# A change to a kernel

A Trainium2 kernel in raw Bass for eight cores. Each change is traced through the code before it is run; then its result is given, and at the end why.

## The inputs

From the reference program:

~~~python
D_MODEL = 1024
BATCH = 32
SEQ = 2048
DEPTH = 1
D_MIX = D_MODEL
D_CONV = D_MIX // 2
D_ATT = D_MIX - D_CONV
N_ATT_HEADS = 8
HEAD_DIM = D_ATT // N_ATT_HEADS
CONV_WIDTH = 31
CONV_PAD = CONV_WIDTH // 2
DILATED_PATTERNS = ((128, 1), (512, 4), (2048, 16))
D_IN = 2 * D_CONV + 3 * D_ATT
D_FF = -(-8 * D_MODEL // (3 * 256)) * 256
N_MOD = 6
EPS = 1e-6
NEG_INF = -1e30
def setup_inputs(seed: int = 0) -> dict:
    key = jax.random.key(seed)
    ks = jax.random.split(key, 18)
    f32 = jnp.float32
    nrm = lambda k, shape, s: jax.random.normal(k, shape, f32) * s
    gain = lambda k, shape: 1.0 + 0.02 * jax.random.normal(k, shape, f32)
    return {
        "x": jax.random.normal(ks[0], (BATCH, SEQ, D_MODEL), f32),
        "c": jax.random.normal(ks[1], (BATCH, D_MODEL), f32),
        "w_ada": nrm(ks[2], (DEPTH, D_MODEL, N_MOD * D_MODEL), D_MODEL ** -0.5),
        "b_ada": nrm(ks[3], (DEPTH, N_MOD * D_MODEL), 0.02),
        "g_mix": gain(ks[4], (DEPTH, D_MODEL)),
        "w_in": nrm(ks[5], (DEPTH, D_MODEL, D_IN), D_MODEL ** -0.5),
        "w_dw": nrm(ks[6], (DEPTH, CONV_WIDTH, D_CONV), CONV_WIDTH ** -0.5),
        "b_dw": nrm(ks[7], (DEPTH, D_CONV), 0.02),
        "g_conv_ln": gain(ks[8], (DEPTH, D_CONV)),
        "b_conv_ln": nrm(ks[9], (DEPTH, D_CONV), 0.02),
        "g_q": gain(ks[10], (DEPTH, HEAD_DIM)),
        "g_k": gain(ks[11], (DEPTH, HEAD_DIM)),
        "w_out": nrm(ks[12], (DEPTH, D_MIX, D_MODEL), D_MIX ** -0.5),
        "g_ffn": gain(ks[13], (DEPTH, D_MODEL)),
        "w_gate": nrm(ks[14], (DEPTH, D_MODEL, D_FF), D_MODEL ** -0.5),
        "w_up": nrm(ks[15], (DEPTH, D_MODEL, D_FF), D_MODEL ** -0.5),
        "w_down": nrm(ks[16], (DEPTH, D_FF, D_MODEL), D_FF ** -0.5),
    }
~~~

## The kernel

This version passes the check below. Parts that the changes do not touch are left out, as marked.

~~~python
import numpy as np
from collections import namedtuple
from contextlib import ExitStack
import concourse.bass as bass
import concourse.mybir as mybir
from concourse.bass_utils import run_bass_kernel_spmd
F32 = mybir.dt.float32
BF16 = mybir.dt.bfloat16
AF = mybir.ActivationFunctionType
ALU = mybir.AluOpType
AX = mybir.AxisListType
NB = 4
S = 2048
D = 1024
NTOK = NB * S
DFF = 2816
NFF = DFF // 128
EPS = 1e-6
PATTERNS = (1, 4, 16)
NT = S // 128
# ... lines 21 to 26 stand in the diff
        self.held = {}
    def wait_ge(self, sem, value):
        if value > self.held.get(id(sem), 0):
            self.raw.wait_ge(sem, value)
            self.held[id(sem)] = value
def attention_steps(half):
    steps = []
    for i in range(2):
        steps.append((2, 512, [(2 * half + i, 0, 128, 0)]))
    for i in range(4):
        jobs = []
# ... lines 38 to 52 left out
def build_nc():
# ... lines 54 to 62 left out
    taps = din("taps", [128, 3072])
# ... lines 64 to 86 left out
    with ExitStack() as es:
        sems = {}
        for name in ("p_ada p_hT p_in p_qkT p_qk p_pv p_ut p_cv p_yT p_O p_h2 p_gu p_dn "
                     "a_sc a_sq a_hT a_sqq a_v a_sg a_exp a_nrm a_ut a_z a_yc a_yT "
                     "a_fsq a_frs a_h2 a_gu a_fc "
                     "v_const v_gq v_ada v_mod v_t1 v_red v_q v_k v_u v_qkT v_K4 v_K1 v_ev v_y v_cv v_bn v_mv v_rm v_res "
                     "v_fmod v_frr v_ft1 v_act v_fm "
                     "g_const g_ones g_rr1 g_rr g_hb g_rq1 g_rq g_qb g_toep g_halo g_rs1 g_rs2 g_rs3 g_rs g_ln1 g_ln "
                     "g_fhb g_fg g_fo "
                     "d_const d_cT d_gq d_gqk d_same d_taps d_mod d_gm d_gqb d_bdw d_V16 d_wob d_wo d_lnp d_gate d_wsc d_fc "
# ... lines 97 to 101 left out
        T = namedtuple("Sems", list(sems))(**sems)
        pp = es.enter_context(nc.psum_tensor("pp", [128, 8, 512], F32))
        def ptv(slot):
            return pp[:, slot, :].bitcast(BF16)
        base = 16512
        def at(name, off, shape, dt):
            return nc.alloc_sbuf_tensor_at("s_" + name, shape, dt, offset=base + off)
# ... lines 109 to 114 left out
        same_sb = at("same_sb", 7680, [128, 8], F32)
        half_sb = at("half_sb", 7712, [128, 16], F32)
        modm = at("modm", 7776, [128, 2, D], F32)
        A0 = 15968
        w_in_sb = at("w_in_sb", A0, [128, 8, 2560], BF16)
        QK0 = A0 + 40960
        QKT = at("QKT", QK0, [128, 8, S], BF16)
        w_out_sb = at("w_out_sb", QK0 + 16384, [128, 8, D], BF16)
        U0 = QK0 + 32768
        Us = at("Us", U0, [128, 64, 16, 8], BF16)
        gln = at("gln", U0, [128, 512], F32)
# ... lines 126 to 134 stand in the diff
        UT = at("UT", V0 + 14336, [128, 2, 4, 130], BF16)
        T0 = V0 + 16640
        toep = at("toep", T0, [128, 64, 3, 128], BF16)
        wa = [at(f"wa{i}", T0 + 8192 * i, [128, 8, 512], BF16) for i in range(5)]
        bch = [at(f"bch{i}", T0 + 40960 + 2048 * i, [NB, 512], F32) for i in range(2)]
        mch = [at(f"mch{i}", T0 + 45056 + 2048 * i, [NB, 512], F32) for i in range(2)]
        R0 = T0 + 49152
        identf = at("identf", R0, [128, 128], F32)
        distf = at("distf", R0 + 512, [128, 640], F32)
        gq_bc = at("gq_bc", R0 + 4096, [128, 512], F32)
        gk_bc = at("gk_bc", R0 + 6144, [128, 512], F32)
        cT_sb = at("cT_sb", R0 + 8192, [128, 8, NB], F32)
        sc = at("sc", R0 + 40960 - 64, [128, 8, NB], BF16)
        t1 = at("t1", R0, [128, D], F32)
        gmix = at("gmix", R0, [128, D], F32)
        hbs = [at(f"hb{i}", R0 + 4096 + 2048 * i, [128, D], BF16) for i in range(2)]
        hTs = [at(f"hT{i}", R0 + 8192 + 2048 * i, [128, 8, 128], BF16) for i in range(3)]
        junk = at("junk", R0 + 14336, [128, D], BF16)
        sqq = at("sqq", R0 + 16384, [128, 1024], F32)
        tqs = [at(f"tq{i}", R0 + 20480 + 2048 * i, [128, 512], F32) for i in range(2)]
        qkbs = [at(f"qkb{i}", R0 + 24576 + 2048 * i, [128, 1024], BF16) for i in range(2)]
        sgs = at("sgs", R0 + 28672, [128, 512], F32)
        xt = [at(f"xt{i}", R0 + (30720, 34816)[i], [128, D], F32) for i in range(2)]
        V4s = [at(f"V4{i}", R0 + 6144 * i, [128, 4, 4, 192], BF16) for i in range(2)]
# ... lines 159 to 166 stand in the diff
        wg = at("wg", A0, [128, 8, DFF], BF16)
        wu = at("wu", A0 + 45056, [128, 8, DFF], BF16)
        wd = at("wd", A0 + 90112, [128, NFF, D], BF16)
        F0 = A0 + 135168
        x1b = [at(f"x1b{i}", F0 + 8192 * i, [128, 2, D], F32) for i in range(2)]
        junkB = at("junkB", F0 + 16384, [128, D], BF16)
        t1B = at("t1B", F0 + 18432, [128, D], F32)
        hbB = [at(f"hbB{i}", F0 + 22528 + 2048 * i, [128, D], BF16) for i in range(2)]
        h2T = [at(f"h2T{i}", F0 + 26624 + 4096 * i, [128, 8, 256], BF16) for i in range(2)]
        sgB = [at(f"sgB{i}", F0 + 34816 + 1024 * i, [128, 256], F32) for i in range(2)]
        actT = [at(f"actT{i}", F0 + 36864 + 512 * i, [128, 256], BF16) for i in range(4)]
# ... lines 178 to 180 left out
        QKTv = QKT[:].rearrange("p c (a w u) -> p c a w u", a=4, u=128)
        QKTs = QKT[:].rearrange("p c (s u) -> p c s u", u=128)
# ... lines 183 to 185 left out
        STEPS = [attention_steps(0), attention_steps(1)]
        def setup_over(q):
            q.wait_ge(T.v_const, 3)
            q.wait_ge(T.a_sc, 1)
            q.wait_ge(T.d_gqk, 16)
        def a1_over(q, b):
            n = (b + 1) * NT
            q.wait_ge(T.p_in, 5 * n)
            q.wait_ge(T.p_qkT, n)
            q.wait_ge(T.v_qkT, n)
            q.wait_ge(T.v_u, n)
# ... lines 197 to 203 stand in the diff
            q.wait_ge(T.v_res, 2 * n)
            for s in range(2):
                q.wait_ge(T.d_st[s], 16 * (n // 2))
        def pe_program():
            q = Queue(nc.tensor)
            e = nc.tensor
            def mm(o, l, r, st, sp):
                return e.matmul(o, lhsT=l, rhs=r, start=st, stop=sp, skip_group_check=True)
            def ada(c):
                q.wait_ge(T.a_sc, 1)
                q.wait_ge(T.d_wa[c % 5], 16 * (c // 5 + 1))
# ... lines 215 to 217 left out
                for kk in range(8):
                    i = mm(pp[0:NB, bank, :], sc[:, kk, :], wa[c % 5][:, kk, :], kk == 0, kk == 7)
# ... lines 220 to 228 left out
            def s3(g):
                hT = hTs[g % 3]
                q.wait_ge(T.a_hT, g + 1)
                for n, (col, bank, free) in enumerate(((1024, 6, T.v_q), (1536, 7, T.v_k), (2048, 0, T.a_v),
# ... lines 233 to 235 left out
                    for kk in range(8):
                        i = mm(pp[:, bank, :], hT[:, kk, :], w_in_sb[:, kk, col:col + 512], kk == 0, kk == 7)
# ... lines 238 to 246 left out
            def qk(b, hp, hf, t):
                G = (b * 8 + hp * 2 + hf) * 10 + t
                p, width, jobs = STEPS[hf][t]
                for hh in range(2):
                    q.wait_ge(T.a_exp, 2 * (G - 2) + hh + 1)
                if p == 1:
                    q.wait_ge(T.v_K4, 4 * (b * 4 + hp + 1))
                if p == 0:
                    q.wait_ge(T.v_K1, b * 4 + hp + 1)
                for hh in range(2):
                    bank = 4 + 2 * (G % 2) + hh
                    rows = slice(64 * hh, 64 * hh + 64)
                    for (key, lo, hi, col) in jobs:
                        if p == 2:
                            for w in range(4):
                                s = key * 4 + w
                                mm(pp[:, bank, w * 128:(w + 1) * 128], QKTs[rows, 4 + hp, s, :], QKTs[rows, hp, s, :],
                                   w == 0, False)
                        elif p == 1:
                            a, j = key
                            mm(pp[:, bank, col:col + 4 * (hi - lo)], K4c[rows, a, j, :, :].rearrange("p w u -> p (w u)"),
                               QKTv[rows, hp, a, :, lo:hi], col == 0, False)
                        else:
                            mm(pp[:, bank, col:col + 8 * (hi - lo)], K1c[rows, key, :, :].rearrange("p s u -> p (s u)"),
                               QKTs[rows, hp, 8 * hf:8 * hf + 8, lo:hi], col == 0, False)
                for hh in range(2):
                    bank = 4 + 2 * (G % 2) + hh
                    slope = cI[:, 2 * p - (2 * hp + hh) + 7, :]
                    if p == 2:
                        i = mm(pp[:, bank, :], slope, Ab[:, 0:128].unsqueeze(1).broadcast_to([128, 4, 128]), False, True)
                    for (key, lo, hi, col) in jobs:
                        if p == 1:
                            z = lo - (32 * key[1] - 16)
                            i = mm(pp[:, bank, col:col + 4 * (hi - lo)], slope, Ab4[:, :, z:z + hi - lo], False, True)
                        elif p == 0:
                            z = lo - (8 * key - 4)
                            i = mm(pp[:, bank, col:col + 8 * (hi - lo)], slope,
                                   Ab1[:, 8 * hf:8 * hf + 8, z:z + hi - lo], False, True)
                    i.then_inc(T.p_qk, 1)
            def pv(b, hp, hf, t):
                un = b * 8 + hp * 2 + hf
                G = un * 10 + t
                p, width, jobs = STEPS[hf][t]
                sl = hp % 2
# ... lines 291 to 297 stand in the diff
                    else:
                        q.wait_ge((T.d_V1, T.d_V4)[p][sl], 256 * (2 * b + hp // 2 + 1))
                    P = PT[(2 * G + hh) % 4]
                    for (key, lo, hi, col) in jobs:
                        n = hi - lo
                        if p == 2:
                            for w in range(4):
                                i = mm(pp[:, 2 * hh + t, w * 128:(w + 1) * 128],
                                       V16[:, 4 * key + w, 64 * hh:64 * hh + 128], P[:, w * 128:(w + 1) * 128], w == 0, False)
                        elif p == 1:
                            a, j = key
                            o = pp[:, 2 * hh + a - 2 * hf, :].rearrange("p (w u) -> p w u", u=128)[:, :, lo:hi]
                            l = V4s[sl][:, a, j, 64 * hh:64 * hh + 128]
                            i = mm(o, l, P[:, col:col + 4 * n].rearrange("p (w u) -> p w u", w=4), False, False)
                        else:
                            for a in range(2):
                                o = pp[:, 2 * hh + a, :].rearrange("p (w u) -> p w u", u=128)[:, :, lo:hi]
                                l = V1s[sl][:, key, 64 * hh:64 * hh + 128]
                                c0 = col + 4 * a * n
                                i = mm(o, l, P[:, c0:c0 + 4 * n].rearrange("p (w u) -> p w u", w=4), False, t == 9)
# ... lines 318 to 325 left out
            def conv(b, k):
                K = b * 16 + k
                q.wait_ge(T.a_ut, K + 1)
                q.wait_ge(T.g_halo, 2 * (b + 1))
                q.wait_ge(T.g_toep, 8)
                q.wait_ge(T.v_cv, K - 1)
                for i4 in range(4):
                    for s in range(3):
                        i = mm(pp[:, 6 + k % 2, i4 * 128:(i4 + 1) * 128], UT[:, k % 2, i4, s:s + 128],
                               toep[:, 4 * k + i4, s, :], s == 0, s == 2)
                i.then_inc(T.p_cv, 1)
# ... lines 337 to 346 stand in the diff
                q.wait_ge(T.a_yc, g + 1)
                q.wait_ge(T.a_yT, g - 1)
                for c in range(4):
                    ins = e.transpose(out=ptv(4 + i % 2)[:, c * 128:(c + 1) * 128], in_=yc[i % 2][:, c * 128:(c + 1) * 128],
                                      identity=ident[:])
                ins.then_inc(T.p_yT, 1)
            def project_conv(b, i):
                g = b * NT + i
# ... lines 355 to 361 stand in the diff
                ada(c)
            for b in range(NB):
                if b == 0:
                    q.wait_ge(T.v_ada, 4)
                else:
                    q.wait_ge(T.v_res, 2 * b * NT)
                    q.wait_ge(T.a_yT, b * NT)
                for it in range(NT + 3):
                    if 0 <= it - 1 < NT:
                        s2(b * NT + it - 1)
# ... lines 372 to 379 left out
                units = [(hp, hf, t) for hp in range(4) for hf in range(2) for t in range(10)]
                qk(b, *units[0])
                for n in range(80):
                    if n + 1 < 80:
                        qk(b, *units[n + 1])
                    pv(b, *units[n])
                ut(b, 0)
                for k in range(16):
                    if k + 1 < 16:
                        ut(b, k + 1)
                    conv(b, k)
                a2_over(q, b)
# ... lines 392 to 401 stand in the diff
                q.wait_ge(T.a_h2, 2 * blk + t)
                for kk in range(8):
                    i = e.transpose(out=ptv(7)[:, kk * 128:(kk + 1) * 128], in_=hbB[t][:, kk * 128:(kk + 1) * 128],
                                    identity=ident[:])
                i.then_inc(T.p_h2, 1)
            def gate_up(J):
                blk, j = divmod(J, NFF)
                xs = blk % 2
                q.wait_ge(T.a_h2, 2 * blk + 2)
                q.wait_ge(T.d_wff[j // 4], 48)
                q.wait_ge(T.v_act, J - 2)
                bank = 4 + J % 3
                for kk in range(8):
                    mm(pp[:, bank, 0:256], wg[:, kk, j * 128:(j + 1) * 128], h2T[xs][:, kk, :], kk == 0, kk == 7)
                for kk in range(8):
                    i = mm(pp[:, bank, 256:512], wu[:, kk, j * 128:(j + 1) * 128], h2T[xs][:, kk, :], kk == 0, kk == 7)
                i.then_inc(T.p_gu, 1)
            def down(J):
                blk, j = divmod(J, NFF)
                q.wait_ge(T.v_act, J + 1)
                for t in range(2):
                    for n in range(2):
                        if j == 0:
                            q.wait_ge((T.v_fm, T.a_fc)[t], 2 * (blk - 1) + n + 1)
                        i = mm(pp[:, 2 * t + n, :], actT[J % 4][:, t * 128:(t + 1) * 128],
# ... lines 427 to 438 left out
        def act_program():
# ... lines 440 to 455 left out
            def s3(g):
                i = g % NT
                q.wait_ge(T.v_red, g)
                for n in range(2):
                    q.wait_ge(T.p_in, 5 * g + n + 1)
                    e.activation(out=sqq[:, n * 512:(n + 1) * 512], in_=pp[:, 6 + n, :],
# ... lines 462 to 464 left out
                e.activation(out=v_sb[g % 2][:].rearrange("p a (t e) -> p a t e", e=64)[:, :, 0:3:2, :],
                             in_=pp[:, 0, :].rearrange("p (a t e) -> p a t e", t=2, e=64), func=AF.Copy)
                e.activation(out=V16[:, SLOT[i], :].rearrange("p (t e) -> p t e", e=64)[:, 0:3:2, :],
                             in_=pp[:, 0, 0:128].rearrange("p (t e) -> p t e", e=64), func=AF.Copy).then_inc(T.a_v, 1)
                q.wait_ge(T.p_in, 5 * g + 4)
                q.wait_ge(T.v_u, g)
                e.activation(out=sgs[:], in_=pp[:, 1, :], func=AF.Sigmoid).then_inc(T.a_sg, 1)
            def exp(G, width):
                for hh in range(2):
                    q.wait_ge(T.p_qk, 2 * G + hh + 1)
                    q.wait_ge(T.p_pv, 2 * (G - 2) + hh + 1)
# ... lines 476 to 485 stand in the diff
                q.wait_ge(T.p_cv, K - 1)
                e.activation(out=UT[:, k % 2, :, 1:129], in_=ptv(4 + k % 2)[:, 0:512].rearrange("p (i u) -> p i u", u=128),
                             func=AF.Copy).then_inc(T.a_ut, 1)
            def z(b, i):
                g = b * NT + i
                q.wait_ge(T.g_rs, 4 * b + i // 4 + 1)
                q.wait_ge(T.a_yc, g - 1)
                e.activation(out=zt[i % 2][:], in_=cv[:, i, :], func=AF.Identity, scale=small[:, 128 + i:129 + i],
                             bias=small[:, 144 + i:145 + i]).then_inc(T.a_z, 1)
            def silu(b, i):
# ... lines 496 to 499 left out
            def yT(b, i):
                g = b * NT + i
                q.wait_ge(T.p_yT, g + 1)
                q.wait_ge(T.p_O, 2 * (g - 1))
                e.activation(out=ycT[i % 2][:], in_=ptv(4 + i % 2)[:, 0:512].rearrange("p (c t) -> p c t", t=128),
                             func=AF.Copy).then_inc(T.a_yT, 1)
            for b in range(NB):
# ... lines 507 to 512 left out
                for it in range(NT + 2):
                    if 0 <= it - 1 < NT:
                        s2(b * NT + it - 1)
                    if it < NT:
                        s1(b * NT + it)
                    if 0 <= it - 2 < NT:
                        s3(b * NT + it - 2)
                a1_over(q, b)
                for un in range(8):
                    for t in range(10):
                        exp((b * 8 + un) * 10 + t, STEPS[un % 2][t][1])
                        if t == 3 and un > 0:
                            norm(b * 8 + un - 1)
                q.wait_ge(T.p_pv, 160 * (b + 1))
                ut(b, 0)
                ut(b, 1)
                norm(b * 8 + 7)
                for k in range(2, 16):
                    ut(b, k)
                a2_over(q, b)
                z(b, 0)
                z(b, 1)
                for i in range(NT):
                    silu(b, i)
                    if i + 2 < NT:
                        z(b, i + 2)
                    yT(b, i)
            def square(blk, t):
# ... lines 541 to 545 left out
            def roots(blk):
                q.wait_ge(T.a_fsq, 2 * blk + 2)
                q.wait_ge(T.v_frr, blk)
                e.activation(out=small[:, 58:60], in_=small[:, 56:58], func=AF.Sqrt,
                             scale=1.0 / D, bias=EPS).then_inc(T.a_frs, 2)
# ... lines 551 to 555 left out
            def empty(blk):
                for n in range(2):
                    q.wait_ge(T.p_dn, (blk + 1) * NFF)
                    q.wait_ge(T.d_o[1], 16 * blk)
                    e.activation(out=ot[1][:, n * 512:(n + 1) * 512], in_=pp[:, 2 + n, :],
# ... lines 561 to 567 left out
            for J in range(NBLK * NFF):
# ... lines 569 to 571 left out
                e.activation(out=sgB[J % 2][:], in_=pp[:, 4 + J % 3, 0:256], func=AF.Silu).then_inc(T.a_gu, 1)
# ... lines 573 to 581 left out
        def dve_program():
# ... lines 583 to 587 left out
            e.tensor_tensor(out=gq_bc[:], in0=gq_bc[:], in1=gk_bc[:], op=ALU.mult).then_inc(T.v_gq, 1)
            q.wait_ge(T.v_gq, 1)
            e.tensor_scalar(out=gq_bc[:], in0=gq_bc[:], scalar1=0.125, scalar2=None, op0=ALU.mult).then_inc(T.v_gq, 1)
            for ee in range(12):
                e.tensor_scalar(out=cI[:, ee, :], in0=identf[:], scalar1=-(2.0 ** (ee - 8)), scalar2=None,
                                op0=ALU.mult)
            q.wait_ge(T.d_const, 16)
            e.tensor_copy(out=Ab[:], in_=distf[:]).then_inc(T.v_const, 2)
            def ada(c):
# ... lines 597 to 601 left out
                e.tensor_tensor(out=mch[s][:], in0=pp[0:NB, bank, :], in1=bch[s][:], op=ALU.add).then_inc(T.v_ada, 1)
            def modulation(b):
                q.wait_ge(T.d_mod, 16 * (b + 1))
                q.wait_ge(T.d_gm, 16 * (b + 1))
                e.scalar_tensor_tensor(out=modm[:, 1, :], in0=modm[:, 1, :], scalar=1.0, in1=gmix[:], op0=ALU.add,
                                       op1=ALU.mult).then_inc(T.v_mod, 1)
            def s1(g):
# ... lines 609 to 612 left out
                e.scalar_tensor_tensor(out=t1[:], in0=xt[s][:], scalar=small[:, 4 + s:5 + s], in1=modm[:, 1, :],
                                       op0=ALU.mult, op1=ALU.mult).then_inc(T.v_t1, 1)
            def s3(g):
# ... lines 616 to 622 left out
                e.tensor_tensor(out=Us[:, :, i, :], in0=pp[:, 2, :].rearrange("p (k c) -> p k c", c=8),
                                in1=sgs[:].rearrange("p (k c) -> p k c", c=8), op=ALU.mult).then_inc(T.v_u, 1)
            def s3b(g):
# ... lines 626 to 628 left out
                e.tensor_tensor(out=tqs[s][:].rearrange("p (h e) -> p h e", e=64),
                                in0=pp[:, 6, :].rearrange("p (h e) -> p h e", e=64),
                                in1=small[:, 48:56].unsqueeze(2).broadcast_to([128, 8, 64]),
                                op=ALU.mult).then_inc(T.v_q, 1)
                q.wait_ge(T.p_qkT, g - 1)
                e.tensor_tensor(out=qkbs[s][:, 512:1024].rearrange("p (h e) -> p h e", e=64),
                                in0=pp[:, 7, :].rearrange("p (h e) -> p h e", e=64),
                                in1=small[:, 56:64].unsqueeze(2).broadcast_to([128, 8, 64]),
                                op=ALU.mult).then_inc(T.v_k, 1)
            def s4(g):
                s = SLOT[g % NT]
                q.wait_ge(T.p_qkT, g + 1)
                e.tensor_copy(out=QKTs[:, :, s, :], in_=ptv(5).rearrange("p (c t) -> p c t", t=128)).then_inc(T.v_qkT, 1)
            def fill4(b, hp):
                q.wait_ge(T.p_qk, 2 * ((b * 8 + 2 * hp - 1) * 10 + 6) if hp > 0 else 0)
                for a in range(4):
                    e.tensor_copy(out=K4c[:, a, :, :, :], in_=QKTv[:, 4 + hp, a, :, :].rearrange("p w (j u) -> p j w u", u=32)
                                  ).then_inc(T.v_K4, 1)
            def fill1(b, hp):
                q.wait_ge(T.p_qk, 20 * (b * 8 + 2 * hp))
                e.tensor_copy(out=K1c[:], in_=QKTs[:, 4 + hp, :, :].rearrange("p s (j u) -> p j s u", u=8)
# ... lines 650 to 668 stand in the diff
                q.wait_ge(T.d_bdw, 16 * (b + 1))
                e.tensor_tensor(out=cvv[:, k], in0=pp[:, 6 + k % 2, :].rearrange("p (i r c) -> p i r c", r=16, c=8),
                                in1=bdw[:, k * 32:(k + 1) * 32].rearrange("p (i c) -> p i c", c=8).unsqueeze(2)
                                .broadcast_to([128, 4, 16, 8]), op=ALU.add).then_inc(T.v_cv, 1)
            def moments(b, i):
                g = b * NT + i
                q.wait_ge(T.v_cv, 16 * (b + 1))
                q.wait_ge(T.v_mv, g - 1)
                e.bn_stats(out=small[:, 64 + 6 * (i % 2):70 + 6 * (i % 2)], in_=cv[:, i, :]).then_inc(T.v_bn, 1)
                q.wait_ge(T.v_bn, g + 1)
                q.wait_ge(T.g_rs, 4 * b)
                e.bn_aggr(out=small[:, 80 + 2 * i:82 + 2 * i],
                          in_=small[:, 64 + 6 * (i % 2):70 + 6 * (i % 2)]).then_inc(T.v_mv, 1)
            def residual(b, i):
# ... lines 683 to 689 stand in the diff
                    e.tensor_tensor(out=ps, in0=ps, in1=gateA[:, cs], op=ALU.mult).then_inc(T.v_rm, 1)
                    q.wait_ge(T.v_rm, 2 * g + n + 1)
                    q.wait_ge(T.d_x2[s], 16 * (g // 2 + 1))
                    e.tensor_tensor(out=xt2[s][:, cs], in0=ps, in1=xt2[s][:, cs], op=ALU.add).then_inc(T.v_res, 1)
            for c in range(4):
                ada(c)
            for b in range(NB):
                if b == 0:
                    setup_over(q)
                else:
                    a3_over(q, b - 1)
# ... lines 701 to 716 left out
                for un in range(b * 8, b * 8 + 8):
                    hp = un % 8 // 2
                    if un % 2 == 1 and hp < 3:
                        fill4(b, hp + 1)
                    evacuate(un)
                    if un % 2 == 1 and hp < 3:
                        fill1(b, hp + 1)
                    if un < b * 8 + 7:
                        attended(un)
# ... lines 726 to 734 left out
            def modulation_f(bb):
                q.wait_ge(T.d_mod, 16 * (NB + bb + 1))
                q.wait_ge(T.d_fc, 16)
                e.scalar_tensor_tensor(out=modm[:, 1, :], in0=modm[:, 1, :], scalar=1.0, in1=gffn_bc[:], op0=ALU.add,
                                       op1=ALU.mult).then_inc(T.v_fmod, 1)
            def prologue(blk):
# ... lines 741 to 745 left out
                for t in range(2):
                    q.wait_ge(T.g_fhb, 2 * blk + t)
                    e.scalar_tensor_tensor(out=t1B[:], in0=x1b[blk % 2][:, t, :], scalar=small[:, 60 + t:61 + t],
                                           in1=modm[:, 1, :], op0=ALU.mult, op1=ALU.mult).then_inc(T.v_ft1, 1)
# ... lines 750 to 752 left out
            def empty(blk):
                for n in range(2):
# ... lines 755 to 757 left out
                    e.tensor_tensor(out=ot[0][:, n * 512:(n + 1) * 512], in0=pp[:, n, :],
                                    in1=gateF[:, n * 512:(n + 1) * 512], op=ALU.mult).then_inc(T.v_fm, 1)
            for J in range(NBLK * NFF):
# ... lines 761 to 763 left out
                e.tensor_tensor(out=actT[J % 4][:], in0=pp[:, 4 + J % 3, 256:512], in1=sgB[J % 2][:],
                                op=ALU.mult).then_inc(T.v_act, 1)
# ... lines 766 to 772 left out
        def pool_program():
# ... lines 774 to 792 left out
            def root(g):
# ... lines 794 to 796 left out
                e.tensor_scalar(out=small[:, 2 + s:3 + s], in0=small[:, s:s + 1], scalar1=1.0 / D, scalar2=EPS,
                                op0=ALU.mult, op1=ALU.add).then_inc(T.g_rr1, 1)
# ... lines 799 to 803 left out
            def shift(g):
                q.wait_ge(T.v_t1, g + 1)
                q.wait_ge(T.p_hT, g - 1)
                e.tensor_tensor(out=hbs[g % 2][:], in0=t1[:], in1=modm[:, 0, :], op=ALU.add).then_inc(T.g_hb, 1)
            def roots(g):
                q.wait_ge(T.v_red, g + 1)
                q.wait_ge(T.g_rq, g)
                e.tensor_scalar(out=small[:, 32:48], in0=small[:, 16:32], scalar1=1.0 / 64, scalar2=EPS,
                                op0=ALU.mult, op1=ALU.add).then_inc(T.g_rq1, 1)
                q.wait_ge(T.g_rq1, g + 1)
                q.wait_ge(T.v_k, g)
                e.tensor_tensor(out=small[:, 48:64], in0=small[:, 32:48], in1=half_sb[:], op=ALU.pow
                                ).then_inc(T.g_rq, 1)
            def gain(g):
                q.wait_ge(T.v_q, g + 1)
                q.wait_ge(T.p_qkT, g - 1)
                q.wait_ge(T.d_gqb, 16 * (g // NT + 1))
                e.tensor_tensor(out=qkbs[g % 2][:, 0:512], in0=tqs[g % 2][:], in1=gqb[:], op=ALU.mult
                                ).then_inc(T.g_qb, 1)
            def ones():
                for s in range(2):
                    e.memset(v_sb[s][:, :, 64:128], 1.0).then_inc(T.g_ones, 1)
# ... lines 826 to 836 stand in the diff
                i.then_inc(T.g_toep, 1)
            def precast(n):
                if n < 2:
                    c0 = n * 1408
                    e.dma_start(out=wgb[:, c0:c0 + 1408], in_=w_gate[:, c0:c0 + 1408]).then_inc(T.d_wsc, 16)
                elif n < 4:
                    c0 = (n - 2) * 1408
                    e.dma_start(out=wub[:, c0:c0 + 1408], in_=w_up[:, c0:c0 + 1408]).then_inc(T.d_wsc, 16)
                else:
                    r0 = (n - 4) * 704
                    e.dma_start(out=wdb[r0:r0 + 704, :], in_=w_down[r0:r0 + 704, :]).then_inc(T.d_wsc, 16)
            def group(b, n):
# ... lines 849 to 854 left out
                e.tensor_scalar(out=va, in0=mv[:, :, 1], scalar1=1.0, scalar2=EPS, op0=ALU.mult, op1=ALU.add
# ... lines 856 to 859 left out
                e.tensor_tensor(out=nm, in0=mv[:, :, 0], in1=rs, op=ALU.mult).then_inc(T.g_rs3, 1)
                q.wait_ge(T.g_rs3, N + 1)
                e.tensor_scalar(out=nm, in0=nm, scalar1=-1.0, scalar2=None, op0=ALU.mult).then_inc(T.g_rs, 1)
            def affine(b, i):
                g = b * NT + i
                q.wait_ge(T.a_z, g + 1)
                q.wait_ge(T.d_lnp, 32 * (b + 1))
                e.tensor_tensor(out=zt[i % 2][:], in0=zt[i % 2][:], in1=gln[:], op=ALU.mult).then_inc(T.g_ln1, 1)
                q.wait_ge(T.g_ln1, g + 1)
                e.tensor_tensor(out=zt[i % 2][:], in0=zt[i % 2][:], in1=bln[:], op=ALU.add).then_inc(T.g_ln, 1)
            for b in range(NB):
                if b == 0:
                    setup_over(q)
                else:
                    a3_over(q, b - 1)
                ones()
# ... lines 876 to 889 stand in the diff
                if b == 0:
                    for n in range(8):
                        expand(n)
# ... lines 893 to 901 stand in the diff
                        affine(b, i)
            def prologue(blk):
                for t in range(2):
                    F = 2 * blk + t
                    q.wait_ge(T.v_ft1, F + 1)
                    q.wait_ge(T.p_h2, F - 1)
                    e.tensor_tensor(out=hbB[t][:], in0=t1B[:], in1=modm[:, 0, :], op=ALU.add).then_inc(T.g_fhb, 1)
            def finish(blk):
                q.wait_ge(T.v_fm, 2 * blk + 2)
                e.tensor_tensor(out=ot[0][:], in0=ot[0][:], in1=x1b[blk % 2][:, 0, :], op=ALU.add).then_inc(T.g_fo, 1)
                q.wait_ge(T.a_fc, 2 * blk + 2)
                q.wait_ge(T.d_gateF, 16 * (blk // 8 + 1))
                e.tensor_tensor(out=ot[1][:], in0=ot[1][:], in1=gateF[:], op=ALU.mult).then_inc(T.g_fg, 1)
# ... lines 915 to 924 left out
        def sp_program():
# ... lines 926 to 946 left out
            def store_v(g):
# ... lines 948 to 950 left out
                e.dma_start(out=vscr[g // NT % 2, SLOT[i] * 128:(SLOT[i] + 1) * 128, :],
                            in_=v_sb[g % 2][:].rearrange("p a e -> p (a e)")).then_inc(T.d_vout[g % 2], 16)
            def load_V16(b, hp):
                q.wait_ge(T.p_pv, 2 * ((b * 8 + 2 * hp - 1) * 10 + 2))
                e.dma_start(out=V16[:], in_=vscr[b % 2, :, hp * 192:(hp + 1) * 192].rearrange("(s u) e -> u s e", u=128)
                            ).then_inc(T.d_V16, 16)
            def load_V(b, hp):
                sl = hp % 2
                if hp >= 2:
                    q.wait_ge(T.p_pv, 20 * (b * 8 + 2 * (hp - 1)))
                src = vscr[b % 2, :, hp * 192:(hp + 1) * 192]
                v4 = src.rearrange("(a w j u) e -> a w u j e", a=4, w=4, u=32)
                for a in range(4):
                    for w in range(4):
                        e.dma_start(out=V4s[sl][w * 32:(w + 1) * 32, a, :, :], in_=v4[a, w]).then_inc(T.d_V4[sl], 16)
                v1 = src.rearrange("(s j u) e -> j s u e", s=16, u=8)
# ... lines 967 to 974 stand in the diff
                q.wait_ge(T.d_st[s], 16 * (g // 2))
                e.dma_start(out=xt2[s][:], in_=x_r[g // NT, g % NT]).then_inc(T.d_x2[s], 16)
            def store_x1(g):
                s = g % 2
                q.wait_ge(T.v_res, 2 * g + 2)
                e.dma_start(out=x1_r[g // NT, g % NT], in_=xt2[s][:]).then_inc(T.d_st[s], 16)
            def load_mod(b, which):
                m0 = which * 3 * D
                e.dma_start(out=modm[:].rearrange("p a n -> p (a n)"),
                            in_=mod_s[b:b + 1, m0:m0 + 2 * D].partition_broadcast(128)).then_inc(T.d_mod, 16)
# ... lines 985 to 991 left out
            for b in range(NB):
# ... lines 993 to 1005 left out
                    if 2 <= it + 1 < NT:
                        load_x(b * NT + it + 1)
                    if it >= 2:
                        store_v(b * NT + it - 2)
                    if b == 0 and 6 <= it < 14:
                        store_mod(it - 2)
                        if it < 12:
                            bias(it)
                a1_over(q, b)
                for s in range(2):
# ... lines 1016 to 1028 stand in the diff
                q.wait_ge(T.p_pv, 160 * (b + 1))
                load_x2(b * NT)
                load_x2(b * NT + 1)
# ... lines 1032 to 1038 stand in the diff
                e.dma_start(out=gateA[:], in_=mod_s[b:b + 1, 2 * D:3 * D].partition_broadcast(128)
                            ).then_inc(T.d_gate, 16)
                for i in range(NT):
                    store_x1(b * NT + i)
                    if i + 2 < NT:
                        load_x2(b * NT + i + 2)
            def load_gate_f(b):
                e.dma_start(out=gateF[:], in_=mod_s[b:b + 1, 5 * D:6 * D].partition_broadcast(128)
                            ).then_inc(T.d_gateF, 16)
            a3_over(q, NB - 1)
            e.dma_start(out=gffn_bc[:], in_=g_ffn[0:1, :].partition_broadcast(128)).then_inc(T.d_fc, 16)
# ... lines 1050 to 1058 left out
            for g in range(NG):
                j0 = g * 4
                j1 = min(NFF, j0 + 4)
                cs = slice(j0 * 128, j1 * 128)
                e.dma_start(out=wg[:, :, cs], in_=wgb[:, cs].rearrange("(k p) n -> p k n", p=128)
                            ).then_inc(T.d_wff[g], 16)
                e.dma_start(out=wu[:, :, cs], in_=wub[:, cs].rearrange("(k p) n -> p k n", p=128)
                            ).then_inc(T.d_wff[g], 16)
                e.dma_start(out=wd[:, j0:j1, :], in_=wdb[cs, :].rearrange("(j p) n -> p j n", p=128)
# ... lines 1068 to 1115 left out
def kernel(x, c, w_ada, b_ada, g_mix, w_in, w_dw, b_dw, g_conv_ln, b_conv_ln, g_q, g_k, w_out, g_ffn,
# ... lines 1117 to 1126 left out
    shared = {
        "w_ada": f(w_ada[0]), "b_ada": f(b_ada[0]).reshape(1, -1), "g_mix": f(g_mix[0]).reshape(1, -1),
        "w_in": f(w_in[0]), "taps": _taps(f(w_dw[0])),
# ... lines 1130 to 1145 left out
~~~

## The check

Each version is built for the chip and then run in the instruction-level simulator with its race detector on. The run must end, and the outputs must be finite and agree with the reference within bounds. A version can fail by a data race, a semaphore race, a deadlock, NaN or inf, wrong values, a read of memory that it has not written, or a refusal by the build. The simulator fills memory that was never written with NaN and refuses most reads of bytes that still belong to an earlier tile.

## Change 1, to the kernel above

~~~diff
--- before.py
+++ after.py
@@ -21,6 +21,7 @@
 NBLK = NTOK // 256
 NG = 6
 SLOT = [4 * (r % 4) + r // 4 for r in range(NT)]
+PO = (0, 2, 6)
 class Queue:
     def __init__(self, raw):
         self.raw = raw
@@ -126,9 +127,10 @@
         bln = at("bln", U0 + 2048, [128, 512], F32)
         V0 = U0 + 16384
         v_sb = [at(f"v_sb{i}", V0 + 1536 * i, [128, 4, 192], BF16) for i in range(2)]
-        V16 = at("V16", V0 + 3072, [128, 16, 192], BF16)
-        taps_sb = at("taps_sb", V0 + 9216, [128, 16, 3, 16], F32)
-        K4c = at("K4c", V0 + 12288, [128, 4, 4, 4, 32], BF16)
+        lz = at("lz", V0, [128, 1024], F32)
+        V16 = at("V16", V0 + 4096, [128, 16, 192], BF16)
+        K4c = at("K4c", V0 + 10240, [128, 4, 4, 4, 32], BF16)
+        taps_sb = at("taps_sb", V0 + 14336, [128, 8, 3, 16], F32)
         xt2 = [at(f"xt2{i}", V0 + 4096 * i, [128, D], F32) for i in range(2)]
         zt = [at(f"zt{i}", V0 + 8192 + 2048 * i, [128, 512], F32) for i in range(2)]
         yc = [at(f"yc{i}", V0 + 12288 + 1024 * i, [128, 512], BF16) for i in range(2)]
@@ -159,8 +161,7 @@
         V1s = [at(f"V1{i}", R0 + 12288 + 6144 * i, [128, 16, 192], BF16) for i in range(2)]
         PT = [at(f"PT{i}", R0 + 24576 + 1024 * i, [128, 512], BF16) for i in range(4)]
         K1c = at("K1c", R0 + 28672, [128, 16, 16, 8], BF16)
-        o_sb = at("o_sb", R0 + 32768, [128, 1024], F32)
-        sm = at("sm", R0 + 36864, [128, 1024], F32)
+        o_sb = [at(f"o_sb{i}", R0 + 32768 + 4096 * i, [128, 1024], F32) for i in range(2)]
         cv = at("cv", R0, [128, 16, 512], F32)
         gateA = at("gateA", R0 + 32768, [128, D], F32)
         ycT = [at(f"ycT{i}", R0 + 36864 + 1024 * i, [128, 4, 128], BF16) for i in range(2)]
@@ -197,7 +198,7 @@
             q.wait_ge(T.a_v, n)
         def a2_over(q, b):
             q.wait_ge(T.p_pv, (b + 1) * 160)
-            q.wait_ge(T.v_y, (b + 1) * 8)
+            q.wait_ge(T.v_y, (b + 1) * 16)
         def a3_over(q, b):
             n = (b + 1) * NT
             q.wait_ge(T.p_O, 2 * n)
@@ -291,7 +292,7 @@
                 for hh in range(2):
                     q.wait_ge(T.a_exp, 2 * G + hh + 1)
                     if p == 2:
-                        q.wait_ge(T.v_ev, 8 * (un - 1) + 4 * t + 2 * hh + 2)
+                        q.wait_ge(T.v_ev, 4 * (un - 1) + 2 * t + hh + 1)
                         q.wait_ge(T.g_ones, 3 * (b + 1))
                         if hp > 0:
                             q.wait_ge(T.d_V16, 16 * (b * 3 + hp))
@@ -337,10 +338,10 @@
             def project_att(b, i):
                 g = b * NT + i
                 for n in range(2):
-                    if i >= 2:
-                        q.wait_ge(T.v_res, 2 * (g - 2) + n + 1)
+                    if i >= 3:
+                        q.wait_ge(T.v_res, 2 * (g - 3) + n + 1)
                     for m in range(4):
-                        mm(pp[:, 2 * (i % 2) + n, :], QKTs[:, m, SLOT[i], :], w_out_sb[:, 4 + m, n * 512:(n + 1) * 512],
+                        mm(pp[:, PO[i % 3] + n, :], QKTs[:, m, SLOT[i], :], w_out_sb[:, 4 + m, n * 512:(n + 1) * 512],
                            m == 0, False)
             def yT(b, i):
                 g = b * NT + i
@@ -355,7 +356,7 @@
                 q.wait_ge(T.a_yT, g + 1)
                 for n in range(2):
                     for m in range(4):
-                        ins = mm(pp[:, 2 * (i % 2) + n, :], ycT[i % 2][:, m, :], w_out_sb[:, m, n * 512:(n + 1) * 512],
+                        ins = mm(pp[:, PO[i % 3] + n, :], ycT[i % 2][:, m, :], w_out_sb[:, m, n * 512:(n + 1) * 512],
                                  False, m == 3)
                     ins.then_inc(T.p_O, 1)
             for c in range(4):
@@ -392,10 +393,14 @@
                 q.wait_ge(T.a_ut, 16 * (b + 1))
                 q.wait_ge(T.d_wo, 16 * (b + 1))
                 project_att(b, 0)
+                project_att(b, 1)
+                q.wait_ge(T.v_cv, 16 * (b + 1))
+                yT(b, 0)
                 for i in range(NT):
+                    if i + 2 < NT:
+                        project_att(b, i + 2)
                     if i + 1 < NT:
-                        project_att(b, i + 1)
-                    yT(b, i)
+                        yT(b, i + 1)
                     project_conv(b, i)
             def heads(blk, t):
                 q.wait_ge(T.g_fhb, 2 * blk + t + 1)
@@ -476,10 +481,12 @@
                     e.activation(out=PT[(2 * G + hh) % 4][:, 0:width], in_=pp[:, 4 + 2 * (G % 2) + hh, 0:width],
                                  func=AF.Exp).then_inc(T.a_exp, 1)
             def norm(un):
-                q.wait_ge(T.v_ev, 8 * un + 8)
-                e.activation(out=sm[:], in_=sm[:], func=AF.Ln).then_inc(T.a_nrm, 1)
-                q.wait_ge(T.a_nrm, 2 * un + 1)
-                e.activation(out=sm[:], in_=sm[:], func=AF.Exp, scale=-1.0).then_inc(T.a_nrm, 1)
+                q.wait_ge(T.v_ev, 4 * un + 4)
+                q.wait_ge(T.v_y, 2 * un)
+                e.activation(out=lz[0:64, :], in_=o_sb[0][64:128, :], func=AF.Ln).then_inc(T.a_nrm, 1)
+                e.activation(out=lz[64:128, :], in_=o_sb[1][0:64, :], func=AF.Ln).then_inc(T.a_nrm, 1)
+                q.wait_ge(T.a_nrm, 3 * un + 2)
+                e.activation(out=lz[:], in_=lz[:], func=AF.Exp, scale=-1.0).then_inc(T.a_nrm, 1)
             def ut(b, k):
                 K = b * 16 + k
                 q.wait_ge(T.p_ut, K + 1)
@@ -650,19 +657,19 @@
                               ).then_inc(T.v_K1, 1)
             def evacuate(un):
                 q.wait_ge(T.p_pv, 20 * (un + 1))
-                q.wait_ge(T.v_y, un)
+                q.wait_ge(T.a_nrm, 3 * un)
+                q.wait_ge(T.v_y, 2 * un)
                 for a in range(2):
-                    cs = slice(a * 512, (a + 1) * 512)
-                    e.tensor_copy(out=o_sb[0:64, cs], in_=pp[0:64, a, :]).then_inc(T.v_ev, 1)
-                    e.tensor_copy(out=sm[0:64, cs], in_=pp[64:128, a, :]).then_inc(T.v_ev, 1)
-                    e.tensor_copy(out=o_sb[64:128, cs], in_=pp[64:128, 2 + a, :]).then_inc(T.v_ev, 1)
-                    e.tensor_copy(out=sm[64:128, cs], in_=pp[0:64, 2 + a, :]).then_inc(T.v_ev, 1)
+                    for hh in range(2):
+                        e.tensor_copy(out=o_sb[hh][:, a * 512:(a + 1) * 512], in_=pp[:, 2 * hh + a, :]).then_inc(T.v_ev, 1)
             def attended(un):
                 hp, hf = un % 8 // 2, un % 2
-                q.wait_ge(T.a_nrm, 2 * un + 2)
-                q.wait_ge(T.v_ev, 8 * un + 8)
-                e.tensor_tensor(out=QKT[:, hp, hf * 1024:(hf + 1) * 1024], in0=o_sb[:], in1=sm[:],
-                                op=ALU.mult).then_inc(T.v_y, 1)
+                q.wait_ge(T.a_nrm, 3 * un + 3)
+                for hh in range(2):
+                    rows = slice(64 * hh, 64 * hh + 64)
+                    q.wait_ge(T.v_ev, 4 * un + 3 + hh)
+                    e.tensor_tensor(out=QKT[rows, hp, hf * 1024:(hf + 1) * 1024], in0=o_sb[hh][rows, :], in1=lz[rows, :],
+                                    op=ALU.mult).then_inc(T.v_y, 1)
             def cv_out(b, k):
                 K = b * 16 + k
                 q.wait_ge(T.p_cv, K + 1)
@@ -683,7 +690,7 @@
                 g = b * NT + i
                 s = i % 2
                 for n in range(2):
-                    ps = pp[:, 2 * s + n, :]
+                    ps = pp[:, PO[i % 3] + n, :]
                     cs = slice(n * 512, (n + 1) * 512)
                     q.wait_ge(T.p_O, 2 * g + n + 1)
                     q.wait_ge(T.d_gate, 16 * (b + 1))
@@ -826,11 +833,11 @@
                 e.memset(V16[:, :, 64:128], 1.0).then_inc(T.g_ones, 1)
             def expand(n):
                 q.wait_ge(T.d_same, 16)
-                q.wait_ge(T.d_taps, 16 * (n // 2 + 1))
+                q.wait_ge(T.d_taps, 16 * (n + 1))
                 q.wait_ge(T.v_ada, 12)
                 for m in range(3):
                     i = e.tensor_tensor(out=toep[:, n * 8:(n + 1) * 8, m, :].rearrange("p k (r c) -> p k r c", c=8),
-                                        in0=taps_sb[:, n % 2 * 8:(n % 2 + 1) * 8, m, :].unsqueeze(3)
+                                        in0=taps_sb[:, :, m, :].unsqueeze(3)
                                         .broadcast_to([128, 8, 16, 8]),
                                         in1=same_sb[:].unsqueeze(1).unsqueeze(1).broadcast_to([128, 8, 16, 8]),
                                         op=ALU.mult)
@@ -876,14 +883,15 @@
                 for it in range(NT + 2):
                     if it < NT:
                         root(b * NT + it)
+                        shift(b * NT + it)
                     if 0 <= it - 2 < NT:
                         roots(b * NT + it - 2)
-                    if it < NT:
-                        shift(b * NT + it)
                     if 0 <= it - 2 < NT:
                         gain(b * NT + it - 2)
                     if b == 0 and 8 <= it < 11:
                         load_ada(it + 1)
+                    if b > 0 and it in (2, 7, 12) and 3 * (b - 1) + it // 5 < 8:
+                        precast(3 * (b - 1) + it // 5)
                     if b == 0 and it == 11:
                         e.dma_start(out=wob[:, :], in_=w_out[:, :]).then_inc(T.d_wob, 16)
                 a1_over(q, b)
@@ -893,9 +901,6 @@
                 q.wait_ge(T.p_pv, 160 * (b + 1))
                 e.memset(UT[:, :, :, 0:1], 0.0).then_inc(T.g_halo, 1)
                 e.memset(UT[:, :, :, 129:130], 0.0).then_inc(T.g_halo, 1)
-                if b < 2:
-                    for n in range(4):
-                        precast(4 * b + n)
                 for n in range(4):
                     group(b, n)
                     for i in range(4 * n, 4 * n + 4):
@@ -967,8 +972,8 @@
                 for j in range(16):
                     e.dma_start(out=V1s[sl][:, j, :], in_=v1[j]).then_inc(T.d_V1[sl], 16)
             def load_taps(n):
-                q.wait_ge(T.g_toep, 2 * n)
-                e.dma_start(out=taps_sb[:].rearrange("p k m r -> p (k m r)"), in_=taps[:, n * 768:(n + 1) * 768]
+                q.wait_ge(T.g_toep, n)
+                e.dma_start(out=taps_sb[:].rearrange("p k m r -> p (k m r)"), in_=taps[:, n * 384:(n + 1) * 384]
                             ).then_inc(T.d_taps, 16)
             def load_x2(g):
                 s = g % 2
@@ -1016,13 +1021,12 @@
                     q.wait_ge(T.d_vout[s], 128 * (b + 1))
                 load_V(b, 0)
                 if b == 0:
-                    load_taps(0)
+                    for n in range(8):
+                        load_taps(n)
                 e.dma_start(out=bdw[:], in_=b_dw[0:1, :].partition_broadcast(128)).then_inc(T.d_bdw, 16)
                 for hp in range(1, 4):
                     load_V(b, hp)
                     load_V16(b, hp)
-                    if b == 0:
-                        load_taps(hp)
                 q.wait_ge(T.p_qk, 160 * (b + 1))
                 q.wait_ge(T.d_wob, 16)
                 e.dma_start(out=w_out_sb[:], in_=wob.rearrange("(k p) n -> p k n", p=128)).then_inc(T.d_wo, 16)
@@ -1032,7 +1036,7 @@
                 q.wait_ge(T.p_ut, 16 * b + 8)
                 e.dma_start(out=gln[:], in_=g_ln[0:1, :].partition_broadcast(128)).then_inc(T.d_lnp, 16)
                 e.dma_start(out=bln[:], in_=b_ln[0:1, :].partition_broadcast(128)).then_inc(T.d_lnp, 16)
-                q.wait_ge(T.v_y, 8 * (b + 1))
+                q.wait_ge(T.v_y, 16 * (b + 1))
                 if b == 0:
                     for s in range(2):
                         q.wait_ge(T.d_mods[s], 96)
~~~

### Trace

Step 1. The hunks in order.
- Adds `PO = (0, 2, 6)`, PSUM bank bases.
- V0 layout: new `lz` at V0+0 (4096 B), `V16` to 4096, `K4c` to 10240, `taps_sb` halved and moved to 14336.
- `o_sb` becomes two tiles, the second in the bytes of `sm`, which is removed.
- `a2_over`: `v_y` 16 per batch.
- `pv`: `v_ev` is 4 per unit.
- `project_att`, `project_conv`, `residual`: three bank pairs; the PE projection loop is reordered, with a `v_cv` wait.
- ACT `norm`: three increments of `a_nrm` per unit, writing `lz`.
- DVE `evacuate` and `attended`: new counts.
- Pool `expand` uses 8 tap groups; `shift` goes before `roots`; `precast` moves.
- SP `load_taps`: eight loads before the other V loads; `v_y` wait 16.

Step 2. V0 map in bytes relative to V0. `v_sb` 0–3072; `lz` 0–4096; `V16` is 16*192*2 = 6144, so 4096–10240; `K4c` is 4096 B, so 10240–14336; `taps_sb` is 8*3*16*4 = 1536, so 14336–15872. Unchanged: `xt2[0]` 0–4096, `xt2[1]` 4096–8192, `zt` 8192–12288, `yc` 12288–14336, `UT` 14336–16416. T0 is V0+16640, so nothing leaves the region. New overlaps to test: `lz` with `v_sb`, `lz` with `xt2[0]`, `taps_sb` with `UT`.

Step 3. `lz` over `v_sb`. Can `norm(0)` write while a `store_v` DMA still reads? SP waits `d_vout[s]` at 128*(b+1) before `load_V(b, 0)`; `pv` waits `d_V4`/`d_V1`; `evacuate(0)` waits `p_pv` 20; `norm(0)` waits `v_ev` 4. That chain orders them.

Step 4. `lz` over `xt2[0]`. SP issues, after the `w_out_sb` load:
`q.wait_ge(T.p_pv, 160 * (b + 1))`, `load_x2(b * NT)`.
For b = 0, g = 0, `load_x2` waits `d_st[0]` at 0, which is no wait, then starts a DMA of 128 x 4096 B into `xt2[0]`, bytes 0–4096. These are all of `lz`.
Who uses `lz` after `p_pv` reaches 160? `evacuate(7)` waits `p_pv` 20*8 = 160 and then raises `v_ev` to 32. `norm(7)` waits `v_ev` 32 and writes `lz` with two Ln and one Exp. `attended(7)` waits `a_nrm` 24 and reads `lz`, raising `v_y` to 16. All of this follows the same `p_pv` 160 that lets SP start the load.
Does a later wait cover it? `q.wait_ge(T.v_y, 16 * (b + 1))` stands on SP after both `load_x2` calls and the `gln`/`bln` loads, so it guards `gateA` but not this load. The earlier SP waits (`p_qk` 160, `d_wob` 16) come before `norm(7)` and do not name `v_y`. Does `norm` wait for the load? It waits `v_ev`, `v_y` 2*un and its own `a_nrm`; none is `d_x2`. `attended` waits `a_nrm` and `v_ev`.
So the DMA write into `xt2[0]` and the ACT writes and DVE reads of `lz` have no order either way. The old denominators were in `sm` at R0+36864, outside `xt2`, and the old `p_pv` wait sufficed for the V16 bytes beneath. This is a data race.
Batches 1 to 3 repeat it: `d_st[0]` at 16*(g//2) speaks of earlier stores only. In values, either x is replaced by reciprocals or the reciprocals by x.

Step 5. `taps_sb` over `UT`. Pool `expand(7)` reads 14336–15872 and raises `g_toep` to 8. ACT `ut(0, 0)` writes `UT[:, 0]`, from 14336, waiting `p_pv` 160, `p_ut` 1 and `p_cv` -1. SP's `load_taps(7)` waits `g_toep` 7, and the V loads of hp 1 to 3 follow it, so expands 0 to 6 are ordered before those pv products. `expand(7)` is not in that chain; `conv` waits `g_toep` 8, yet `ut(0, 0)` and `ut(0, 1)` precede conv 0. PE's `ut` lies in lines left out and could wait, so this is a second race only as far as printed lines reach. In time, `expand(7)` falls far earlier than the end of attention.

Step 6. Counts of the norm chain. `evacuate` gives 4 `v_ev` per unit in order (a0,h0),(a0,h1),(a1,h0),(a1,h1). `pv` at t = 0, hh = 1 wants 4*(un-1)+2, the second copy of the last unit: correct. t = 1, hh = 0 wants +3: correct. `attended` wants 4*un+3 and +4: correct. `evacuate(un)` waits `a_nrm` 3*un and `v_y` 2*un, both from unit un-1, whose `attended` precedes on DVE. `norm(un-1)` comes at t = 3 of unit un and needs only earlier evacuation. No cycle.

Step 7. Halves. With the weight slice `64 * hh : 64 * hh + 128`, hh = 0 puts values on partitions 0–63 and sums on 64–127; hh = 1 the reverse. `lz[0:64]` from `o_sb[0][64:128]` and `lz[64:128]` from `o_sb[1][0:64]` match. Both DVE inputs of `attended` start on the same partition, which avoids the quadrant hazard the Trainium skill describes on its VectorE page.

Step 8. PSUM banks. i = 0, 1, 2 take 0–1, 2–3, 6–7, and i = 3 returns to 0–1 after `v_res` 2*(g-3)+n+1. Could banks 6–7 meet `cv_out`? `q.wait_ge(T.v_cv, 16 * (b + 1))` precedes `project_att(b, 2)`. Transposes stay in banks 4–5, and `a_yT` g-1 guards their reuse. The next batch waits `v_res` 2*b*NT. These close.

Step 9. Pool order. `shift(it)` now precedes `roots(it - 2)`. If DVE runs `s3b(it - 2)`, probably a consumer of `g_rq`, before `s1(it)`, a cycle would result; that loop is in lines 701–716, left out, so it is undecided here.

Step 10. Taps and precast. `load_taps(n)` waits `g_toep` n, and `expand(n)` waits `d_taps` 16*(n+1); the columns are n*384, 8*384 = 3072. The Pool reaches `expand` after `a1_over` without needing SP's later loads. `precast` covers 0–2, 3–5, 6–7 over b = 1, 2, 3: eight in all.

Step 11. Weighing. The unordered pair in step 4 is present on every schedule, with all deciding lines printed: the `load_x2(b * NT)` DMA into V0+0 against `norm(b*8+7)` and `attended` on `lz`. Step 5 is a likely second race; step 9 is an unseen possibility of a hang that would come earlier. The expected first failure is a data race at the end of batch 0's attention.

Verdict before the run: it fails with a data race (chance of passing: 3 in 100).

### Result

The version failed with a data race.

~~~text
RaceCondition: Single-core race (core 0)
WRITE(s_xt20_64) without proper synchronization with prior op READ(s_lz_60) which is DVE instruction #186, but this WRITE is only synchronized with DVE instructions through #185. The current op is SDMA packets on HWDGE queue of SP (qSPDynamicHW) engines 0,1,2,3,4,5,6,7,8,9,10,11,12,13,14,15 (#206 on engine 0).
Prior Instruction I-10550 : DVE TensorTensor out=[dt.bfloat16@s_QKT_53_set+6144:[[16384, 64], [1, 1024]]] in=[dt.float32@s_o_sb0_112_set:[[1024, 64], [1, 1024]], dt.float32@s_lz_60_set:[[1024, 64], [1, 1024]]] op=AluOpType.mult  update:S[v_y]++1
Current Instruction I-429 :  SP DMACopy out=[dt.float32@s_xt20_64_set:[[1024, 128], [1, 1024]]] in=[dt.float32@x_set:[[16384, 128], [1, 1024]]] queue=qSPDynamicHW mode=Copy oob_is_err=True cce_op=AluOpType.bypass single_packet=False ant_dge_precooked=True  update:S[d_x20]+=16
~~~

## Trying a fix

Step 4 found this: I-429 is `load_x2(0)`; DVE #186, at QKT+6144 on 64 rows, is `attended(6)`'s first product, also later than what `p_pv` 160 covers. SP needs `v_y` 16 before the load. Step 5's likely `taps_sb` race with `UT` needs `g_toep` 8 on ACT.

~~~diff
--- before.py
+++ after.py
@@ -490,4 +490,5 @@
             def ut(b, k):
                 K = b * 16 + k
+                q.wait_ge(T.g_toep, 8)
                 q.wait_ge(T.p_ut, K + 1)
                 q.wait_ge(T.p_cv, K - 1)
@@ -1032,4 +1033,5 @@
                 e.dma_start(out=w_out_sb[:], in_=wob.rearrange("(k p) n -> p k n", p=128)).then_inc(T.d_wo, 16)
                 q.wait_ge(T.p_pv, 160 * (b + 1))
+                q.wait_ge(T.v_y, 16 * (b + 1))
                 load_x2(b * NT)
                 load_x2(b * NT + 1)
~~~

`v_y` 16*(b+1) follows every use of `lz` in the batch, through `attended(b*8+7)` and the `a_nrm` wait before it. No printed line before that product needs a load SP now delays. Pool reaches `expand(7)` without ACT's `ut`, so `g_toep` 8 closes no printed cycle. The left-out order of `attended(7)` and the later batches, which the race hid, keep some risk, but a pass is likely. Chance of passing: 86 in 100.

The patched version failed with a data race.

~~~text
RaceCondition: Single-core race (core 0)
WRITE(s_UT_70) without proper synchronization with prior op READ(s_taps_sb_63) which is Pool instruction #146, but this WRITE is only synchronized with Pool instructions through #145.
Prior Instruction I-1942 :  PL TensorTensor out=[dt.bfloat16@s_toep_71_set+21504:[[24576, 128], [384, 8], [1, 128]]] in=[dt.float32@s_taps_sb_63_set:[[384, 128], [48, 8], [1, 16], [0, 8]], dt.float32@s_same_sb_49_set:[[8, 128], [0, 8], [0, 16], [1, 8]]] op=AluOpType.mult 
Current Instruction I-1946 :  PL Memset out=[dt.bfloat16@s_UT_70_set:[[1040, 128], [130, 8]]] mode=Const constant=0  update:S[g_halo]++1
~~~

### A second try, on top of the first

The run shows a hidden fault from the overlap of step 5: the first patch ordered ACT's writes of `UT` but not Pool's own halo memsets. Prior I-1942, Pool #146, is the m = 0 product of `expand(7)`, since toep offset 21504 = 56*384; it reads `taps_sb`. Current I-1946 is the first `g_halo` memset, column 0 of `UT`. Change 1 put `taps_sb` at V0+14336, under `UT`. SP's `load_taps(7)` waits `g_toep` 7, which covers Pool through #145, the last product of `expand(6)`. Nothing before the memset waits for the eighth count; `p_pv` 160 carries none, and queue order on Pool is not taken as completion. Pool must wait `g_toep` 8 before the memsets. The increment sits on the last of the three products of `expand(7)`, so it covers #146.

~~~diff
--- before.py
+++ after.py
@@ -901,4 +901,5 @@
                         expand(n)
                 q.wait_ge(T.p_pv, 160 * (b + 1))
+                q.wait_ge(T.g_toep, 8)
                 e.memset(UT[:, :, :, 0:1], 0.0).then_inc(T.g_halo, 1)
                 e.memset(UT[:, :, :, 129:130], 0.0).then_inc(T.g_halo, 1)
~~~

Pool itself raises `g_toep` to 8 earlier in its program, so the wait always ends and orders both halo memsets after the tap reads. With the ACT wait from the first try, all printed first writers of `UT` are now covered. In batches 1 to 3 the count already stands. What remains is the risk of a further fault in the norm, projection or later batches, which has not yet been reached. Chance of passing: 87 in 100.

The patched version passed the check.

The run confirms that the printed accesses to `lz` and `taps_sb` are now ordered; the patched version was not run on a chip. It cures both. `load_x2(b * NT)` no longer overlaps the normalisation, and the SP wait also delays `load_x2(b * NT + 1)`, which needs no such order. The later `v_y` wait on SP is now redundant. ACT's `g_toep` wait, not tested alone, rests partly on left-out PE lines.

## Why change 1 failed

A buffer may be refilled once its last readers and writers are known to be done, through a direct wait or a chain of waits. The DMA page of the Trainium skill says SDMA engines do not wait on semaphores, only the issuing sequencer does. Before the change `sm` lay outside `xt2`. A chip run could be harmed by this first race (not run).

The second message shows that the race detector does not take Pool queue order alone as completion. Both Pool instructions cover all 128 partitions from the same start, so each Q7 core meets only its own partitions; harm on a chip from this pair is not shown. Before the change, `taps_sb` ended at V0+12288, below `UT`.

The trace in hindsight. The forecast was right. Step 4 decided it: the same DMA, the same bytes and the same insufficient `p_pv` wait. It paired the load with `norm(7)` and `attended(7)`; the reported reader is `attended(6)`, also uncovered, which the step did not list.

Step 5 held for the overlap and for `expand(7)` as the uncovered reader. It named ACT's `ut(0, 0)` as the writer, while the second run reported Pool's own halo memset, which the step did not list. No run reported the ACT pair, so that stays likely.

Step 6 is false in one detail: it says `norm(un-1)` needs only earlier evacuation, but `norm(un-1)` also waits `v_y` 2*(un-1), which `attended(un-2)` raises; that `attended` comes earlier on DVE, so the finding of no cycle stands. Step 2's overlap list omits `K4c` on `zt[1]`, 10240–12288.

Step 9 rested on left-out lines; the patched version keeps that Pool order and ran to the end, so no hang arises there.

To carry over. When a change moves a buffer into bytes that a later DMA or engine write refills, list the last readers and writers of those bytes on every engine, the new writer's own included. Check that the new writer's waits are ordered after all of them, directly or through a chain of other waits, and not only after an earlier stage such as the matmuls.
